# A change to a kernel

A Trainium2 kernel in raw Bass. Each change is traced through the code before it is run; then its result is given, and at the end why.

## The inputs

From the reference program:

~~~python
D_MODEL = 1024
BATCH = 1
SEQ = 256
DEPTH = 1
DEC_BATCH = 8
DEC_SEQ = 1
PAST_LEN = 2048
PAGE_SIZE = 128
D_CONV = D_MODEL // 2
CONV_GROUPS = 4
CONV_WIDTH = 3
D_REC = D_MODEL // 2
N_REC_HEADS = 4
HEAD_K = D_REC // N_REC_HEADS
HEAD_V = D_REC // N_REC_HEADS
D_MIX = D_CONV + D_REC
CHUNK = 64
N_META = 16
N_EXPERTS = 32
TOP_K = 4
D_FF = D_MODEL
SWIGLU_LIMIT = 7.0
SWIGLU_ALPHA = 1.702
EPS = 1e-5
SPLIT_SIZES = (D_CONV, D_CONV, D_CONV, D_REC, D_REC, D_REC, D_REC)
SPLIT_POINTS = tuple(int(p) for p in np.cumsum(SPLIT_SIZES)[:-1])
D_IN = sum(SPLIT_SIZES)
kernel_name = "hymba_conv_hgrn2_moe_step"
_drawn_inputs = setup_inputs
def setup_inputs(seed: int = 0) -> dict:
    key = jax.random.key(seed)
    ks = jax.random.split(key, 20)
    f32 = jnp.float32
    nrm = lambda k, shape, s: jax.random.normal(k, shape, f32) * s
    return {
        "x_prompt": nrm(ks[0], (BATCH, SEQ, D_MODEL), 1.0),
        "x_sample": nrm(ks[1], (DEC_BATCH, DEC_SEQ, D_MODEL), 1.0),
        "state_conv": nrm(ks[2], (DEPTH, DEC_BATCH, CONV_WIDTH - 1, D_CONV), 1.0),
        "state_rec": nrm(ks[3], (DEPTH, DEC_BATCH, N_REC_HEADS, HEAD_K, HEAD_V), 0.5),
        "meta_tokens": nrm(ks[4], (N_META, D_MODEL), 1.0),
        "norm_mix": 1.0 + nrm(ks[5], (DEPTH, D_MODEL), 0.02),
        "w_in": nrm(ks[6], (DEPTH, D_MODEL, D_IN), D_MODEL ** -0.5),
        "conv_w": nrm(ks[7], (DEPTH, CONV_WIDTH, D_CONV), CONV_WIDTH ** -0.5),
        "rec_lower_bound": nrm(ks[8], (DEPTH + 1, D_REC), 0.1),
        "rec_norm": 1.0 + nrm(ks[9], (DEPTH, D_REC), 0.02),
        "w_out": nrm(ks[10], (DEPTH, D_MIX, D_MODEL), D_MIX ** -0.5),
        "norm_ffn": 1.0 + nrm(ks[11], (DEPTH, D_MODEL), 0.02),
        "router_w": nrm(ks[12], (DEPTH, D_MODEL, N_EXPERTS), D_MODEL ** -0.5),
        "router_b": nrm(ks[13], (DEPTH, N_EXPERTS), 0.01),
        "expert_w1": nrm(ks[14], (DEPTH, N_EXPERTS, D_MODEL, 2 * D_FF), D_MODEL ** -0.5),
        "expert_b1": nrm(ks[15], (DEPTH, N_EXPERTS, 2 * D_FF), 0.01),
        "expert_w2": nrm(ks[16], (DEPTH, N_EXPERTS, D_FF, D_MODEL), D_FF ** -0.5),
        "expert_b2": nrm(ks[17], (DEPTH, N_EXPERTS, D_MODEL), 0.01),
        "norm_final": 1.0 + nrm(ks[18], (D_MODEL,), 0.02),
    }
def setup_inputs(seed=0):
    import zlib
    import numpy as np
    out = dict(_drawn_inputs(seed))
    spreads = {}
    factors = {'rec_norm': 2.934,
     'expert_b1': 8.0,
     'expert_b2': 8.0,
     'norm_final': 8.447,
     'router_b': 3.802}
    for name, (base, spread) in spreads.items():
        noise = np.random.default_rng([zlib.crc32(name.encode()), seed]).standard_normal(out[name].shape)
        drawn = base * np.exp(spread * noise) if base else spread * noise
        out[name] = __import__('jax').numpy.asarray(drawn.astype(out[name].dtype))
    for name, factor in factors.items():
        out[name] = (out[name] * factor).astype(out[name].dtype)
    return out
~~~

## The kernel

This version passes the check below. Parts that the changes do not touch are left out, as marked.

~~~python
import concourse.bass as bass
from concourse import mybir
from contextlib import ExitStack
F32 = mybir.dt.float32
BF16 = mybir.dt.bfloat16
U32 = mybir.dt.uint32
I32 = mybir.dt.int32
ALU = mybir.AluOpType
ACT = mybir.ActivationFunctionType
AX = mybir.AxisListType
P = 128
D = 1024
KT = D // P
HALF = D // 2
NS, NM, NP = 8, 16, 256
S0C, P0C = 0, NS + NM
TOK = NS + NM + NP
NT = NP + NS
HEADS = 4
E = 32
# ... lines 21 to 26 stand in the diff
ALPHA = 1.702
BG, CG, HV, QG, FX, IV, OG = range(7)
ORDER = [2, 0, 1]
TILE_COL = [P0C, P0C + P, 0]
TILE_ROWS = [P, P, NS + NM]
WIDE = [4 * P, 4 * P, P]
def bcast(ap, shape):
    return ap.to_broadcast(shape)
def build_step(nc, x_prompt, x_sample, state_conv, state_rec, meta_tokens, norm_mix, w_in, conv_w,
               rec_lower_bound, rec_norm, w_out, norm_ffn, router_w, router_b, expert_w1, expert_b1,
               expert_w2, expert_b2, norm_final,
               y_prompt, y_sample, new_conv_prompt, new_rec_prompt, new_conv_sample, new_rec_sample):
    ctx = ExitStack()
# ... lines 40 to 48 stand in the diff
            a = top[0]
            top[0] += n
            assert top[0] <= ARENA, top[0]
            return mem[:, a:a + n]
        ident = take(P)
# ... lines 54 to 61 left out
        lb2 = take(2 * 512)
        xT = take(KT * TOK)
        kk = take(3 * 512)
        logf = take(3 * 512)
        vtok = take(3 * 512)
        sog = take(2 * 512)
        kk_meta = take(512)
        qC = take(2 * 512)
        kkC = take(2 * 512)
        qS = take(HEADS * 32)
        kS = take(HEADS * NS)
        qhat = take(2 * 512)
        srec = take(2 * 512)
        bx = take(4 * TOK)
        ctmp = take(TOK)
# ... lines 77 to 82 stand in the diff
            return mem[:, ap.offset + at:ap.offset + at + n]
        spans3, blocks3 = cut(spans, P), cut(blocks, P)
        lb3, xT3, kk3, logf3, vtok3, sog3 = cut(lb2, 512), cut(xT, TOK), cut(kk, 512), cut(logf, 512), cut(vtok, 512), cut(sog, 512)
        qC3, kkC3, qS3, kS3, qhat3, srec3 = cut(qC, 512), cut(kkC, 512), cut(qS, 32), cut(kS, NS), cut(qhat, 512), cut(srec, 512)
# ... lines 87 to 99 left out
        rbrow = small[0:1, 40:72]
# ... lines 101 to 108 stand in the diff
        ex3 = cut(hi[:, 0:1024], 512)
        wl3 = cut(hi[:, 1024:2048], 512)
        sc3 = cut(hi[:, 2048:3072], 512)
# ... lines 112 to 124 left out
        h3 = cut(from_(kk, 3 * D), D)
        hn3 = cut(from_(vtok, 3 * D), D)
        hnT3 = cut(xT[:, 0:KT * NT], NT)
        gffn = qhat
        b2_sb = bx[0:E, 0:D]
        route = from_(spans, 2 * LEVELS * P)
# ... lines 131 to 136 left out
        comb3 = cut(route[:, 192:288], E)
        member3 = cut(route[:, 288:384], E)
        posm3 = cut(route[:, 384:480], E)
        iota32 = route[:, 480:512]
        iota64 = route[:, 512:576]
        row_valid = route[:, 576:579]
        member_b3 = cut(route[:, 580:628].bitcast(BF16), E)
        stack = route[:, 640:672]
        ones_b = route[:, 672:736].bitcast(BF16)
        strict_b = route[:, 736:800].bitcast(BF16)
        ones = route[:, 800:800 + P]
# ... lines 148 to 175 stand in the diff
        pool_const, pool_link, dve_link = [sem(n) for n in ("pool_const", "pool_link", "dve_link")]
        ident_sb, own_sb, fS_sb, s0f_sb, mixc_ps = [
            sem(n) for n in ("ident_sb", "own_sb", "fS_sb", "s0f_sb", "mixc_ps")]
        gains_ps, gains_sb, x_sq, rstd_x, xn_sb, xT_ps, xT_act, xT_dve, crow_ps, cT_sb = [
            sem(n) for n in ("gains_ps", "gains_sb", "x_sq", "rstd_x", "xn_sb", "xT_ps", "xT_act", "xT_dve",
                             "crow_ps", "cT_sb")]
        lb_sub, lb_exp = [sem(n) for n in ("lb_sub", "lb_exp")]
# ... lines 183 to 194 left out
        vdiag_sb, outer_ps, snew_sb, os_ps, os_sb = [
            sem(n) for n in ("vdiag_sb", "outer_ps", "snew_sb", "os_ps", "os_sb")]
        mix_ps, h_sb, h_sq, hrstd_act, hn_sb, hnT_ps, hnT_act, hnT_dve, logit_ps = [
            sem(n) for n in ("mix_ps", "h_sb", "h_sq", "hrstd_act", "hn_sb", "hnT_ps", "hnT_act", "hnT_dve",
                             "logit_ps")]
# ... lines 200 to 210 stand in the diff
        STEPS = [(c, l) for c in range(2) for l in range(LEVELS + 1)]
        PIECES = []
        for s, (c, l) in enumerate(STEPS):
# ... lines 214 to 229 left out
        def score_no(s):
# ... lines 231 to 242 stand in the diff
        def run_passes(eng, first, later):
            first(0)
            eng.wait_ge(max_sb, 1)
            most = eng.value_load(maxcount_i[0:1, 0:1], min_val=0, max_val=NT)
            with eng.If(most > CAP):
# ... lines 248 to 263 stand in the diff
                sp.dma_start(x3[:, i, :], x_prompt[0, i * P:(i + 1) * P, :]).then_inc(x_in[i], 16)
            sp.dma_start(x3[0:NS, 2, :], x_sample[:, 0, :]).then_inc(x_in[2], 16)
            sp.dma_start(x3[NS:NS + NM, 2, :], meta_tokens).then_inc(x_in[2], 16)
            sp.dma_start(w_sb[FX], w_group(FX)).then_inc(win_in[FX], 16)
            sp.dma_start(w_sb[IV], w_group(IV)).then_inc(win_in[IV], 16)
            sp.dma_start(w_sb[QG], w_group(QG)).then_inc(win_in[QG], 16)
# ... lines 270 to 276 left out
            sp.dma_start(w_sb[CG], w_group(CG)).then_inc(win_in[CG], 16)
            wout_v = w_out[0].rearrange("(t p) n -> p t n", p=P)
            sp.wait_ge(q_ps, HEADS)
# ... lines 280 to 301 stand in the diff
            sp.wait_ge(state_sb, 3)
            sp.dma_start(new_rec_prompt[0, 0].rearrange("h k v -> k h v"),
# ... lines 304 to 338 stand in the diff
            sp.wait_ge(fin_sb, 3)
            sp.dma_start(y_sample[:, 0, :], h3[0:NS, 2]).then_inc(out_done, 16)
            sp.wait_ge(conv_out, 32)
# ... lines 342 to 344 left out
        def _(pool):
            linked = [0]
            def link(ins):
                linked[0] += 1
                ins.then_inc(pool_link, 1)
                pool.wait_ge(pool_link, linked[0])
# ... lines 351 to 384 left out
            pool.tensor_tensor(vdiag.rearrange("p (b v) -> p b v", b=NS),
                               bcast(vtok3[:, 2, 0:P].unsqueeze(1), [P, NS, P]),
                               bcast(own.unsqueeze(2), [P, NS, P]), ALU.mult).then_inc(vdiag_sb, 1)
            pool.wait_ge(s0_in, 16 * HEADS)
            pool.wait_ge(fS_sb, 1)
# ... lines 390 to 395 stand in the diff
                pool.dma_start(h3[:, i], x_prompt[0, i * P:(i + 1) * P, :]).then_inc(xres_in, 16)
            pool.dma_start(h3[0:NS, 2], x_sample[:, 0, :]).then_inc(xres_in, 16)
            pool.wait_ge(o_ps, 2)
            pool.dma_start(gffn, norm_ffn[0].unsqueeze(0).to_broadcast([P, D])).then_inc(gffn_in, 16)
# ... lines 400 to 420 left out
            for g in range(4):
                last = keep(stack, ALU.not_equal, -32 * g, 1, [[-1, E]], 1.0)
# ... lines 423 to 429 stand in the diff
            act.dma_start(gain_rows[0:8, :], norm_mix[0].rearrange("(t p) -> t p", p=P)).then_inc(gain_in, 16)
# ... lines 431 to 443 left out
            for i in range(3):
                r = TILE_ROWS[i]
                act.activation(rstd[0:r, i:i + 1], ssq[0:r, i:i + 1], ACT.Sqrt, bias=eps_col[0:r],
                               scale=1.0 / D).then_inc(rstd_x, 1)
# ... lines 448 to 513 left out
            for n, i in enumerate(ORDER):
# ... lines 515 to 518 left out
                act.activation(hrstd[0:r, i:i + 1], hssq[0:r, i:i + 1], ACT.Sqrt, bias=eps_col[0:r],
                               scale=1.0 / D).then_inc(hrstd_act, 1)
            act.wait_ge(hnT_ps, 1)
            act.activation(hnT3[:, :, 2 * P:NT], ps[:, 3, 0:KT * NS].rearrange("p (t b) -> p t b", t=KT), ACT.Copy)
            for i in range(2):
                act.wait_ge(hnT_ps, i + 2)
                act.activation(hnT3[:, 0:4, i * P:(i + 1) * P],
                               ps[:, (0, 6)[i], :].rearrange("p (t b) -> p t b", t=4), ACT.Copy).then_inc(hnT_act, 1)
            act.wait_ge(logitT_ps, 1)
# ... lines 528 to 567 stand in the diff
            for i in range(3):
# ... lines 569 to 571 left out
                act.activation(fsq[0:r], h3[0:r, i], ACT.Square, accum_out=fssq[0:r, i:i + 1]).then_inc(h_sq, 1)
                act.wait_ge(h_sq, 3 + i + 1)
                act.activation(frstd[0:r, i:i + 1], fssq[0:r, i:i + 1], ACT.Sqrt, bias=eps_col[0:r],
                               scale=1.0 / D).then_inc(hrstd_act, 1)
        @block.vector
        def _(dve):
            linked = [0]
            def link(ins):
                linked[0] += 1
                ins.then_inc(dve_link, 1)
                dve.wait_ge(dve_link, linked[0])
# ... lines 583 to 610 left out
            for h in range(HEADS):
                rows = slice(32 * h, 32 * h + 32)
# ... lines 613 to 763 left out
            for n, i in enumerate(ORDER):
# ... lines 765 to 770 left out
                else:
                    left, right = h3[0:NS, 2, 0:HALF], h3[0:NS, 2, HALF:D]
# ... lines 773 to 808 left out
            link(dve.tensor_tensor(eq_all, eq_all, bcast(gate4.unsqueeze(3), [P, 3, TOPK, E]), ALU.mult))
            dve.tensor_reduce(comb3, eq_all.rearrange("p i j e -> p i e j"), AX.X, ALU.add).then_inc(comb_sb, 1)
            dve.wait_ge(pos_ps, 1)
# ... lines 812 to 876 stand in the diff
            dve.tensor_tensor(h3[0:NS, 2, HALF:D], h3[0:NS, 2, HALF:D], late0, ALU.add).then_inc(fin_sum, 1)
# ... lines 878 to 885 left out
        def _(pe):
            mm = pe.matmul
# ... lines 888 to 895 left out
            for i in range(3):
# ... lines 897 to 900 left out
                for t in range(KT):
                    r, at = TILE_ROWS[i], TILE_COL[i]
# ... lines 903 to 905 left out
            def rows_of(g, i, bank, done, first=False):
                at = TILE_COL[i]
# ... lines 908 to 1047 left out
            def mix_samples(first):
                for t in range(4):
                    for n in range(2):
                        k = t if first else 4 + t
                        at = 64 * (t % 2) + 32 * n
# ... lines 1053 to 1073 left out
            def turn_rows(n, i, bank):
# ... lines 1075 to 1079 left out
                last.then_inc(hnT_ps, 1)
            turn_rows(0, 2, 3)
            mix(1, False).then_inc(mix_ps, 1)
            turn_rows(1, 0, 0)
            turn_rows(2, 1, 6)
            pe.wait_ge(hnT_act, 2)
# ... lines 1086 to 1101 stand in the diff
            last.then_inc(logitT_ps, 1)
            pe.wait_ge(logitT_sb, 1)
            for i in range(3):
                r = [P, P, NS][i]
# ... lines 1106 to 1112 stand in the diff
                    mm(ps[:, 6, i * E:(i + 1) * E], strict_b if m == i else ones_b, member_b3[:, m],
                       start=(m == 0), stop=(m == i))
# ... lines 1115 to 1228 stand in the diff
          "expert_w2", "expert_b2", "norm_final"]
OUTPUT_SHAPES = [(1, NP, D), (NS, 1, D), (1, 1, 2, HALF), (1, 1, HEADS, P, P), (1, NS, 2, HALF),
                 (1, NS, HEADS, P, P)]
def kernel(**inputs):
# ... lines 1233 to 1239 stand in the diff
        arrays[f"in_{name}"] = a
        args.append(nc.dram_tensor(f"in_{name}", a.shape, mybir.dt.from_np(a.dtype), kind="ExternalInput").ap())
    for i, shape in enumerate(OUTPUT_SHAPES):
# ... lines 1243 to 1246 left out
~~~

## The check

Each version is built for the chip and then run in the instruction-level simulator with its race detector on. The run must end, and the outputs must be finite and agree with the reference within bounds. A version can fail by a data race, a semaphore race, a deadlock, NaN or inf, wrong values, a read of memory that it has not written, or a refusal by the build. The simulator fills memory that was never written with NaN and refuses most reads of bytes that still belong to an earlier tile. The race detector takes semaphore waits and drains, with what follows from them, as order. Queue order serves between TensorE's matmuls and transposes, except in the row-tile case below; on another engine it does not order a compute instruction's write after an earlier compute instruction's read, whatever the distance. It also counts as data races, when nothing orders them, two engines on one PSUM bank and 32-partition quadrant, reads included; two matmuls from different row tiles of one tiling mode into one bank and quadrant; and two Pool instructions in which different Q7 cores both read or both write the same 16 partitions, the cores being counted from each operand's start partition. A wait on an engine's compute instruction covers its earlier compute instructions. Most reads of SBUF or PSUM bytes last written under another tensor's name are refused, padding included.

## Change 1, to the kernel above

~~~diff
--- before.py
+++ after.py
@@ -21,6 +21,9 @@
 TOPK = 4
 CAP = 64
 PASSES = -(-NT // CAP)
+PAIRS = E // 2
+SLOTS = 16
+LOADS = 24
 LEVELS = 7
 EPS = 1e-5
 LIMIT = 7.0
@@ -40,9 +43,8 @@
     with ctx:
         def sem(name):
             return ctx.enter_context(nc.semaphore(name))
-        w1r = ctx.enter_context(nc.sbuf_tensor("w1r", [P, 8, 2048], F32))
-        w2r = ctx.enter_context(nc.sbuf_tensor("w2r", [P, 8, 2048], F32))
-        ARENA = 20440
+        ring = ctx.enter_context(nc.sbuf_tensor("ring", [P, SLOTS, 2048], F32))
+        ARENA = 23500
         mem = ctx.enter_context(nc.sbuf_tensor("mem", [P, ARENA], F32))
         top = [0]
         def take(n):
@@ -77,6 +79,8 @@
         cT = take(4 * 2 * NS)
         nconv = take(4 * (2 + 2 * NS))
         yT = take(KT * TOK)
+        b1_parts = take(1024).bitcast(BF16)
+        b1_raw = take(2048)
         def cut(ap, n):
             return ap.rearrange("p (a n) -> p a n", n=n)
         def from_(ap, n, at=0):
@@ -101,8 +105,8 @@
         maxcount = small[:, 72:73]
         maxcount_i = small[:, 73:74].bitcast(I32)
         decay_all = small[:, 80:88]
-        hi = w2r[:, 4:6, :].rearrange("p a n -> p (a n)")
-        lo = w2r[:, 6:8, :].rearrange("p a n -> p (a n)")
+        hi = ring[:, 12:14, :].rearrange("p a n -> p (a n)")
+        lo = ring[:, 8:10, :].rearrange("p a n -> p (a n)")
         x3 = cut(hi[:, 0:3072], D)
         xn3 = cut(lo[:, 0:3072], D)
         gain_rows = lo[0:24, 3072:3200]
@@ -148,28 +152,31 @@
         combT = route[0:E, 928:928 + NT]
         logitT = route[:, 1200:1200 + NT]
         eq_all = from_(qhat, 3 * TOPK * E).rearrange("p (i j e) -> p i j e", i=3, j=TOPK)
-        oh4 = from_(qhat, 2 * 3 * CAP, 384).rearrange("p (k i s) -> p k i s", k=2, i=3)
-        ohg4 = from_(srec, 2 * 3 * P).rearrange("p (k i s) -> p k i s", k=2, i=3)
-        ohgT = from_(kkC, NT)
-        late = from_(kkC, HALF, 384)
-        xg, xgT3 = from_(lb2, HALF), cut(from_(lb2, HALF, HALF), CAP)
-        b1r = from_(yT, 2048)[0:1, :]
-        glu, sig, lin, act = [from_(xT, 512, 512 * n) for n in range(4)]
-        actT3 = cut(from_(qC, HALF), P)
-        ysb = from_(qC, HALF, HALF)
+        def halves_of(ap):
+            return cut(ap.bitcast(BF16), D)
+        hn_hi_mid_lo = [halves_of(from_(qC, 1536)), halves_of(from_(yT, 1536)), halves_of(from_(b1_raw, 1536))]
+        oh5 = from_(bx, 2 * 192, 1024).bitcast(BF16).rearrange("p (k i e s) -> p k i e s", k=2, i=3, e=2)
+        ohg5 = from_(b1_raw, 2 * 384, 1536).rearrange("p (k i e s) -> p k i e s", k=2, i=3, e=2)
+        ohgT = route[:, 1464:1464 + NT]
+        late = from_(lb2, HALF, 512)
+        xgT4 = from_(xT, 2 * D).rearrange("p (k t s) -> p k t s", k=2, t=KT)
+        glu, sig, lin = [from_(vtok, D, D * n) for n in range(3)]
+        actT3 = cut(sig, P)
+        ysb = from_(qhat, D)
+        sel4 = from_(qS, 128)[0:96, :].bitcast(BF16).rearrange("p (k e s) -> p k e s", k=2, e=2)
         gfin = from_(bx, D)
-        fsq = from_(xT, D)
-        late0 = from_(xT, HALF, D)[0:NS, :]
+        fsq = glu
+        late0 = from_(sig, HALF)[0:NS, :]
         ps = ctx.enter_context(nc.psum_tensor("ps", [P, 8, 512], F32))
-        psA = ps[:, 0:2, :].rearrange("p a n -> p (a n)")
+        psA = ps[:, 0:4, :].rearrange("p a n -> p (a n)")
+        psY = ps[:, 4:6, :].rearrange("p a n -> p (a n)")
         x_in = [sem(f"x_in{i}") for i in range(3)]
         gain_in, lb_in, crow_in, s0_in, const_in, xres_in, gffn_in, b2_in, gfin_in = [
             sem(n) for n in ("gain_in", "lb_in", "crow_in", "s0_in", "const_in", "xres_in",
                              "gffn_in", "b2_in", "gfin_in")]
         win_in = [sem(f"win_in{g}") for g in range(7)]
         wout_in = [sem(f"wout_in{g}") for g in range(2)]
-        w1_in = [sem(f"w1_in{t}") for t in range(8)]
-        w2_in = [sem(f"w2_in{t}") for t in range(8)]
+        ring_in = [sem(f"ring_in{t}") for t in range(SLOTS)]
         b1_in = sem("b1_in")
         out_done, state_out, rec_out, conv_out = [
             sem(n) for n in ("out_done", "state_out", "rec_out", "conv_out")]
@@ -200,11 +207,11 @@
         logitT_ps, logitT_sb, gate_sub, gate_exp, member_sb, pos_ps, combT_ps, combT_sb, comb_sb, max_sb = [
             sem(n) for n in ("logitT_ps", "logitT_sb", "gate_sub", "gate_exp", "member_sb", "pos_ps", "combT_ps",
                              "combT_sb", "comb_sb", "max_sb")]
-        pos_moved, oh_sb, ohg_sb, xg_ps, xg_sb, xgT_ps, xgT_sb, ohgT_ps, ohgT_sb = [
-            sem(n) for n in ("pos_moved", "oh_sb", "ohg_sb", "xg_ps", "xg_sb", "xgT_ps", "xgT_sb", "ohgT_ps",
-                             "ohgT_sb")]
-        w1_used, w2_used, b1_used, glu_sb, sig_sb, lin_sb, gl_sb, act_sb, actT_ps, actT_sb, y_sb = [
-            sem(n) for n in ("w1_used", "w2_used", "b1_used", "glu_sb", "sig_sb", "lin_sb", "gl_sb", "act_sb",
+        pos_moved, oh_sb, ohg_sb, xgT_ps, xgT_sb, ohgT_ps, ohgT_sb, parts_sb, b1_sb = [
+            sem(n) for n in ("pos_moved", "oh_sb", "ohg_sb", "xgT_ps", "xgT_sb", "ohgT_ps", "ohgT_sb",
+                             "parts_sb", "b1_sb")]
+        a_ps, w_used, glu_sb, sig_sb, lin_sb, gl_sb, act_sb, actT_ps, actT_sb, y_sb = [
+            sem(n) for n in ("a_ps", "w_used", "glu_sb", "sig_sb", "lin_sb", "gl_sb", "act_sb",
                              "actT_ps", "actT_sb", "y_sb")]
         rows_ps, added, late_sb, fin_sum, fin_sb, route_const = [
             sem(n) for n in ("rows_ps", "added", "late_sb", "fin_sum", "fin_sb", "route_const")]
@@ -231,12 +238,10 @@
             return SCORES.index(("score", s))
         def w_group(g):
             return w_in[0].rearrange("(t p) n -> p t n", p=P)[:, :, g * 512:(g + 1) * 512]
-        def slots(ring, a):
+        def slots(a):
             return ring[:, a:a + 2, :].rearrange("p a n -> p (a n)")
-        w_sb = {g: cut(slots(ring, a), 512) for g, (ring, a) in {
-            FX: (w1r, 4), IV: (w2r, 0), QG: (w1r, 6), OG: (w2r, 2), BG: (w1r, 0), HV: (w1r, 2),
-            CG: (w1r, 4)}.items()}
-        wout_sb = [cut(slots(w1r, 6), D), cut(slots(w2r, 0), D)]
+        w_sb = {g: cut(slots(a), 512) for g, a in {FX: 6, IV: 14, QG: 10, OG: 0, BG: 2, HV: 4, CG: 6}.items()}
+        wout_sb = [cut(slots(10), D), cut(slots(14), D)]
         w1_v = expert_w1[0].rearrange("e (t p) n -> e t p n", p=P)
         w2_v = expert_w2[0].rearrange("e (r a p) n -> e r p a n", a=2, p=P)
         block = ctx.enter_context(nc.Block())
@@ -248,16 +253,19 @@
                 with eng.Fori(1, PASSES) as c:
                     with eng.If(most > c * CAP):
                         later(c)
-        def each_expert(eng, c, body, start=0):
-            with eng.Fori(start, E // 2 - 1) as i:
+        def each_pair(eng, c, body, start=0):
+            with eng.Fori(start, PAIRS // 2 - 1) as i:
                 for k in range(2):
                     body(c, i, k, False)
-            body(c, E // 2 - 1, 0, False)
-            body(c, E // 2 - 1, 1, True)
+            body(c, PAIRS // 2 - 1, 0, False)
+            body(c, PAIRS // 2 - 1, 1, True)
         def num(c, i, k):
-            return c * E + i * 2 + k
-        def use(c, i):
-            return c * (E // 2) + i
+            return c * PAIRS + i * 2 + k
+        def landed(eng, c, i, k, j):
+            pos = LOADS * k + j
+            slot = pos % SLOTS
+            eng.wait_ge(ring_in[slot], (c * (PAIRS // 2) + i) * 48 + 16 * (pos // SLOTS) + 16)
+            return slot
         @block.sync
         def _(sp):
             for i in range(2):
@@ -280,22 +288,21 @@
             sp.dma_start(wout_sb[0], wout_v[:, 0:4, :]).then_inc(wout_in[0], 16)
             sp.wait_ge(iv_ps, 3)
             sp.dma_start(wout_sb[1], wout_v[:, 4:8, :]).then_inc(wout_in[1], 16)
-            def load_w1(t, e):
-                sp.dma_start(w1r[:, t, :], w1_v[e, t]).then_inc(w1_in[t], 16)
-            def load_w2(k, r, e):
-                sp.dma_start(cut(w2r[:, 4 * k + r, :], D), w2_v[e, r]).then_inc(w2_in[4 * k + r], 16)
-            def load_b1(e):
-                sp.dma_start(b1r, expert_b1[0, e:e + 1, :] if isinstance(e, int)
-                             else expert_b1[0, bass.ds(e, 1), :]).then_inc(b1_in, 16)
+            def load(k, j, e):
+                slot = (LOADS * k + j) % SLOTS
+                if j < 16:
+                    sp.dma_start(ring[:, slot, :], w1_v[e, j // 2]).then_inc(ring_in[slot], 16)
+                else:
+                    sp.dma_start(cut(ring[:, slot, :], D), w2_v[e, (j - 16) // 2]).then_inc(ring_in[slot], 16)
             sp.wait_ge(og_ps, 3)
-            load_w2(0, 2, 0)
-            load_w2(0, 3, 0)
+            for j in range(2):
+                load(0, j, j % 2)
             sp.wait_ge(hv_ps, 4)
-            for t in range(4):
-                load_w1(t, 0)
+            for j in range(2, 6):
+                load(0, j, j % 2)
             sp.wait_ge(cg_ps, 4)
-            load_w1(4, 0)
-            load_w1(5, 0)
+            for j in range(6, 8):
+                load(0, j, j % 2)
             sp.wait_ge(snew_sb, 2 * HEADS)
             for h in range(HEADS):
                 sp.dma_start(new_rec_sample[0, :, h].rearrange("b k v -> k b v"), s0[:, h]).then_inc(state_out, 16)
@@ -304,35 +311,29 @@
                          srec3[:, 0].rearrange("p (h v) -> p h v", h=HEADS)).then_inc(rec_out, 16)
             sp.wait_ge(os_ps, HEADS)
             sp.wait_ge(state_out, 16 * HEADS)
-            load_w2(1, 2, 1)
-            load_w2(1, 3, 1)
+            for j in range(8, 10):
+                load(0, j, j % 2)
             sp.wait_ge(mixc_ps, 3)
-            load_w1(6, 0)
-            load_w1(7, 0)
+            for j in range(10, 12):
+                load(0, j, j % 2)
             sp.wait_ge(yrec_sb, 3)
-            load_w2(1, 0, 1)
-            load_w2(1, 1, 1)
+            for j in range(12, 14):
+                load(0, j, j % 2)
             sp.wait_ge(mix_ps, 3)
-            load_w2(0, 0, 0)
-            load_w2(0, 1, 0)
-            load_b1(0)
-            sp.wait_ge(b1_used, 1)
-            load_b1(1)
-            for t in range(8):
-                sp.wait_ge(w1_used, t + 1)
-                load_w1(t, 1)
-            def load(c, i, k, last):
+            for j in range(14, 16):
+                load(0, j, j % 2)
+            for j in range(16, LOADS):
+                sp.wait_ge(w_used, j - SLOTS + 1)
+                load(0, j, j % 2)
+            def load_pair(c, i, k, last):
                 n = num(c, i, k)
-                e = i * 2 + k
-                sp.wait_ge(b1_used, n)
-                load_b1(e)
-                for t in range(8):
-                    sp.wait_ge(w1_used, n * 8 - 7 + t)
-                    load_w1(t, e)
-                for r in range(4):
-                    sp.wait_ge(w2_used, n * 4 - 7 + r)
-                    load_w2(k, r, e)
-            run_passes(sp, lambda c: each_expert(sp, c, load, start=1), lambda c: each_expert(sp, c, load))
+                for j in range(LOADS):
+                    sp.wait_ge(w_used, n * LOADS + j - SLOTS + 1)
+                    load(k, j, i * 4 + 2 * k + j % 2)
+            def first_loads(c):
+                load_pair(c, 0, 1, False)
+                each_pair(sp, c, load_pair, start=1)
+            run_passes(sp, first_loads, lambda c: each_pair(sp, c, load_pair))
             for i in range(2):
                 sp.wait_ge(fin_sb, i + 1)
                 sp.dma_start(y_prompt[0, i * P:(i + 1) * P, :], h3[:, i]).then_inc(out_done, 16)
@@ -390,6 +391,15 @@
             for h in range(HEADS):
                 pool.tensor_tensor(s0[:, h], s0[:, h], bcast(fS3[:, h].unsqueeze(2), [P, NS, P]), ALU.mult)\
                     .then_inc(s0f_sb, 1)
+            for part in range(3):
+                pool.dma_start(b1_raw[32 * part:32 * part + 32, :], expert_b1[0]).then_inc(b1_in, 16)
+            pool.wait_ge(b1_in, 48)
+            link(pool.tensor_copy(b1_parts[0:96, :], b1_raw[0:96, :]))
+            link(pool.tensor_tensor(b1_raw[0:96, :], b1_raw[0:96, :], b1_parts[0:96, :], ALU.subtract))
+            pool.tensor_copy(b1_parts[32:64, :], b1_raw[32:64, :])
+            link(pool.tensor_copy(b1_parts[64:96, :], b1_raw[64:96, :]))
+            link(pool.tensor_tensor(b1_parts[64:96, :], b1_raw[64:96, :], b1_parts[64:96, :], ALU.subtract))
+            pool.memset(b1_raw[:, 0:1536], 0.0).then_inc(b1_sb, 1)
             pool.wait_ge(state_ps, 3)
             pool.wait_ge(outer_ps, 2 * HEADS)
             for i in range(2):
@@ -423,7 +433,18 @@
                 if g < 3:
                     link(last)
             last.then_inc(route_const, 1)
-            pool.wait_ge(rows_ps, 6)
+            pool.wait_ge(b1_sb, 1)
+            for n, i in enumerate(ORDER):
+                r = [P, P, NS][i]
+                hi_r, mid_r, lo_r = [hn_hi_mid_lo[i][0:r, part, :] for part in range(3)]
+                pool.wait_ge(mix_ps, 3)
+                pool.wait_ge(hn_sb, n + 1)
+                link(pool.tensor_copy(hi_r, hn3[0:r, i]))
+                pool.wait_ge(hnT_ps, n + 1)
+                link(pool.tensor_tensor(hn3[0:r, i], hn3[0:r, i], hi_r, ALU.subtract))
+                link(pool.tensor_copy(mid_r, hn3[0:r, i]))
+                pool.tensor_tensor(lo_r, hn3[0:r, i], mid_r, ALU.subtract).then_inc(parts_sb, 1)
+            pool.wait_ge(rows_ps, 3)
             pool.dma_start(gfin, norm_final.unsqueeze(0).to_broadcast([P, D])).then_inc(gfin_in, 16)
         @block.scalar
         def _(act):
@@ -528,40 +549,38 @@
             act.activation(logitT, ps[:, 2, 0:NT], ACT.Copy).then_inc(logitT_sb, 1)
             act.wait_ge(gate_sub, 1)
             act.activation(gate4, gate4, ACT.Exp).then_inc(gate_exp, 1)
-            def copy_xg(n):
-                act.wait_ge(xg_ps, n + 1)
-                act.activation(xg, ps[:, 2, :], ACT.Copy).then_inc(xg_sb, 1)
-            def copy_xgT(n):
-                act.wait_ge(xgT_ps, n + 1)
-                act.activation(xgT3.rearrange("p (a q) s -> p q a s", a=2),
-                               ps[:, 2, :].rearrange("p (q a s) -> p q a s", q=4, a=2), ACT.Copy)\
-                    .then_inc(xgT_sb, 1)
-            def expert(c, i, k, last):
+            def copy_xgT(n, k):
+                for half in range(2):
+                    act.wait_ge(xgT_ps, n * 2 + half + 1)
+                    act.activation(xgT4[:, k, 4 * half:4 * half + 4],
+                                   ps[:, 6 + half, :].rearrange("p (t s) -> p t s", t=4), ACT.Copy)\
+                        .then_inc(xgT_sb, 1)
+            def pair(c, i, k, last):
                 n = num(c, i, k)
-                act.wait_ge(glu_sb, n + 1)
-                act.activation(sig, glu, ACT.Sigmoid, scale=ALPHA).then_inc(sig_sb, 1)
+                for half in range(2):
+                    act.wait_ge(glu_sb, n * 2 + half + 1)
+                    at = slice(half * HALF, (half + 1) * HALF)
+                    act.activation(sig[:, at], glu[:, at], ACT.Sigmoid, scale=ALPHA).then_inc(sig_sb, 1)
+                if not last:
+                    copy_xgT(n + 1, 1 - k)
                 act.wait_ge(ohgT_ps, n + 1)
-                act.activation(ohgT, ps[:, 3, 0:NT], ACT.Copy).then_inc(ohgT_sb, 1)
-                if not last:
-                    copy_xg(n + 1)
-                act.wait_ge(actT_ps, n + 1)
-                act.activation(actT3, ps[:, 4, :].rearrange("p (c s) -> p c s", c=4), ACT.Copy)\
-                    .then_inc(actT_sb, 1)
-                if not last:
-                    copy_xgT(n + 1)
-                act.wait_ge(w2_used, n * 4 + 4)
-                act.activation(ysb, ps[:, 3, :], ACT.Copy).then_inc(y_sb, 1)
+                act.activation(ohgT, ps[:, 4, 0:NT], ACT.Copy).then_inc(ohgT_sb, 1)
+                for half in range(2):
+                    act.wait_ge(actT_ps, n * 2 + half + 1)
+                    act.activation(actT3[:, 4 * half:4 * half + 4],
+                                   ps[:, 6 + half, :].rearrange("p (t s) -> p t s", t=4), ACT.Copy)\
+                        .then_inc(actT_sb, 1)
+                act.wait_ge(w_used, n * LOADS + LOADS)
+                act.activation(ysb, psY, ACT.Copy).then_inc(y_sb, 1)
             def first_pass(c):
-                act.wait_ge(conv_out, 32)
-                copy_xg(0)
-                copy_xgT(0)
+                act.wait_ge(parts_sb, 3)
+                copy_xgT(0, 0)
                 act.wait_ge(combT_ps, 1)
                 act.activation(combT, ps[0:E, 5, 0:NT], ACT.Copy).then_inc(combT_sb, 1)
-                each_expert(act, c, expert)
+                each_pair(act, c, pair)
             def later_pass(c):
-                copy_xg(c * E)
-                copy_xgT(c * E)
-                each_expert(act, c, expert)
+                copy_xgT(c * PAIRS, 0)
+                each_pair(act, c, pair)
             run_passes(act, first_pass, later_pass)
             act.wait_ge(fin_sum, 1)
             act.activation(late0, late[CAP:CAP + NS, :], ACT.Copy).then_inc(late_sb, 1)
@@ -812,65 +831,76 @@
             pos = ps[:, 6, 0:3 * E].rearrange("p (i e) -> p i e", e=E)
             link(dve.scalar_tensor_tensor(posm3, pos, 1.0, member3, ALU.add, ALU.mult))
             link(dve.tensor_scalar(posm3, posm3, -1.0, None, ALU.add))
-            def one_hots(n, k, e):
-                col = bass.ds(e, 1)
-                dve.tensor_tensor(oh4[:, k], bcast(posm3[:, :, col], [P, 3, CAP]),
-                                  bcast(iota64.unsqueeze(1), [P, 3, CAP]), ALU.is_equal).then_inc(oh_sb, 1)
+            def one_hots(n, k, p):
+                def of_pair(ap3):
+                    return bcast(ap3[:, :, bass.ds(p * 2, 2)].unsqueeze(3), [P, 3, 2, CAP])
+                dve.tensor_copy(sel4[:, k], bcast(stack[0:96, bass.ds(p * 2, 2)].unsqueeze(2), [96, 2, CAP]))
+                dve.tensor_tensor(oh5[:, k], of_pair(posm3),
+                                  bcast(iota64.unsqueeze(1).unsqueeze(1), [P, 3, 2, CAP]), ALU.is_equal)\
+                    .then_inc(oh_sb, 1)
                 dve.wait_ge(oh_sb, n + 1)
-                for half in range(2):
-                    last = dve.tensor_tensor(ohg4[:, k, :, CAP * half:CAP * half + CAP], oh4[:, k],
-                                             bcast(comb3[:, :, col], [P, 3, CAP]), ALU.mult)
-                last.then_inc(ohg_sb, 1)
+                dve.tensor_tensor(ohg5[:, k], oh5[:, k], of_pair(comb3), ALU.mult).then_inc(ohg_sb, 1)
             def add_rows(nth):
                 dve.wait_ge(rows_ps, nth * 3 + 1)
-                dve.tensor_tensor(h3[:, 0], h3[:, 0], ps[:, 6:8, :].rearrange("p a n -> p (a n)"), ALU.add)\
+                dve.tensor_tensor(h3[0:NS, 2, 0:HALF], h3[0:NS, 2, 0:HALF], ps[0:NS, 5, :], ALU.add)
+                dve.tensor_tensor(late[CAP:CAP + NS, :], late[CAP:CAP + NS, :], ps[CAP:CAP + NS, 5, :], ALU.add)\
                     .then_inc(added, 1)
-                dve.wait_ge(rows_ps, nth * 3 + 2)
-                dve.tensor_tensor(h3[:, 1], h3[:, 1], ps[:, 4:6, :].rearrange("p a n -> p (a n)"), ALU.add)\
-                    .then_inc(added, 1)
-                dve.wait_ge(rows_ps, nth * 3 + 3)
-                dve.tensor_tensor(h3[0:NS, 2, 0:HALF], h3[0:NS, 2, 0:HALF], ps[0:NS, 3, :], ALU.add)
-                dve.tensor_tensor(late[CAP:CAP + NS, :], late[CAP:CAP + NS, :], ps[CAP:CAP + NS, 3, :], ALU.add)\
-                    .then_inc(added, 1)
-            def expert(c, i, k, last, adds="before"):
+                for m in range(2):
+                    dve.wait_ge(rows_ps, nth * 3 + 2 + m)
+                    dve.tensor_tensor(h3[:, m], h3[:, m],
+                                      ps[:, 2 * m:2 * m + 2, :].rearrange("p a n -> p (a n)"), ALU.add)\
+                        .then_inc(added, 1)
+            def pair(c, i, k, last, adds=True, first=False):
                 n = num(c, i, k)
                 if not last:
-                    if adds != "first":
+                    if not first:
                         dve.wait_ge(ohgT_ps, n)
                     one_hots(n + 1, 1 - k, i * 2 + k + 1)
-                if adds == "before":
+                if not first:
+                    dve.wait_ge(y_sb, n)
+                for half in range(2):
+                    at = slice(half * HALF, (half + 1) * HALF)
+                    if half == 0:
+                        dve.wait_ge(a_ps, n + 1)
+                    else:
+                        dve.wait_ge(w_used, n * LOADS + 16)
+                    dve.tensor_scalar(glu[:, at], psA[:, half * D:(half + 1) * D:2], LIMIT, None, ALU.min)\
+                        .then_inc(glu_sb, 1)
+                    dve.tensor_scalar(lin[:, at], psA[:, half * D + 1:(half + 1) * D:2], -LIMIT, LIMIT, ALU.max,
+                                      ALU.min).then_inc(lin_sb, 1)
+                for half in range(2):
+                    at = slice(half * HALF, (half + 1) * HALF)
+                    dve.wait_ge(lin_sb, n * 2 + half + 1)
+                    dve.scalar_tensor_tensor(lin[:, at], lin[:, at], 1.0, glu[:, at], ALU.add, ALU.mult)\
+                        .then_inc(gl_sb, 1)
+                for half in range(2):
+                    at = slice(half * HALF, (half + 1) * HALF)
+                    dve.wait_ge(gl_sb, n * 2 + half + 1)
+                    dve.wait_ge(sig_sb, n * 2 + half + 1)
+                    dve.tensor_tensor(lin[:, at], lin[:, at], sig[:, at], ALU.mult).then_inc(act_sb, 1)
+                if adds:
                     add_rows(n)
-                if adds == "two":
-                    add_rows(0)
-                    dve.wait_ge(added, 3)
-                    add_rows(1)
-                dve.wait_ge(w1_used, n * 8 + 8)
-                dve.tensor_scalar(glu, psA[:, 0:D:2], LIMIT, None, ALU.min).then_inc(glu_sb, 1)
-                dve.tensor_scalar(lin, psA[:, 1:D:2], -LIMIT, LIMIT, ALU.max, ALU.min).then_inc(lin_sb, 1)
-                dve.wait_ge(lin_sb, n + 1)
-                dve.scalar_tensor_tensor(lin, lin, 1.0, glu, ALU.add, ALU.mult).then_inc(gl_sb, 1)
-                dve.wait_ge(gl_sb, n + 1)
-                dve.wait_ge(sig_sb, n + 1)
-                dve.tensor_tensor(act, lin, sig, ALU.mult).then_inc(act_sb, 1)
             def first_pass(c):
                 dve.wait_ge(rec_out, 16)
+                dve.wait_ge(conv_out, 32)
                 one_hots(0, 0, 0)
                 link(dve.tensor_reduce(maxcount, ps[:, 6, 3 * E:4 * E], AX.X, ALU.max))
                 dve.tensor_copy(maxcount_i, maxcount).then_inc(max_sb, 1)
                 link(dve.memset(late[CAP:CAP + NS, :], 0.0))
-                expert(c, 0, 0, False, adds="first")
-                expert(c, 0, 1, False, adds="two")
-                each_expert(dve, c, expert, start=1)
-                add_rows(E)
+                dve.wait_ge(parts_sb, 3)
+                pair(c, 0, 0, False, first=True)
+                pair(c, 0, 1, False)
+                each_pair(dve, c, pair, start=1)
+                add_rows(PAIRS)
             def later_pass(c):
-                dve.wait_ge(ohgT_ps, c * E)
+                dve.wait_ge(ohgT_ps, c * PAIRS)
                 dve.tensor_scalar(posm3, posm3, -float(CAP), None, ALU.add).then_inc(pos_moved, 1)
                 dve.wait_ge(pos_moved, c)
-                one_hots(c * E, 0, 0)
-                expert(c, 0, 0, False, adds="none")
-                expert(c, 0, 1, False)
-                each_expert(dve, c, expert, start=1)
-                add_rows(c * E + E)
+                one_hots(c * PAIRS, 0, 0)
+                pair(c, 0, 0, False, adds=False)
+                pair(c, 0, 1, False)
+                each_pair(dve, c, pair, start=1)
+                add_rows(c * PAIRS + PAIRS)
             run_passes(dve, first_pass, later_pass)
             dve.memset(small[:, 91:92], 0.0).then_inc(fin_sum, 1)
             dve.wait_ge(late_sb, 1)
@@ -1086,16 +1116,6 @@
             pe.wait_ge(hnT_dve, 2)
             pe.wait_ge(const_in, 32)
             pe.wait_ge(route_const, 1)
-            order = [(0, 0), (1, 0), (0, 1), (1, 1)]
-            def bias(half, n2):
-                col = half * D + n2 * 512
-                return mm(psA[64 * half:64 * half + 64, n2 * 512:(n2 + 1) * 512], ones[0:1, 0:CAP],
-                          b1r[:, col:col + 512], start=True, stop=False)
-            def biases(n):
-                pe.wait_ge(b1_in, n * 16 + 16)
-                for half, n2 in order:
-                    last = bias(half, n2)
-                last.then_inc(b1_used, 1)
             for t in range(KT):
                 g = t % 4
                 last = mm(ps[32 * g:32 * g + 32, 2, 0:NT], router3[:, t], hnT3[:, t], start=(t < 4), stop=(t >= 4))
@@ -1106,7 +1126,6 @@
                 out = ps[0:r, 7, i * E:(i + 1) * E]
                 mm(out, ones[0:1, 0:r], rbrow, start=True, stop=False)
                 mm(out, logitT[:, i * P:i * P + r], stack, start=False, stop=True).then_inc(logit_ps, 1)
-            biases(0)
             pe.wait_ge(member_sb, 1)
             for i in range(3):
                 for m in range(i + 1):
@@ -1115,114 +1134,114 @@
             for m in range(3):
                 last = mm(ps[:, 6, 3 * E:4 * E], ones_b, member_b3[:, m], start=(m == 0), stop=(m == 2))
             last.then_inc(pos_ps, 1)
-            def pick(n, k):
+            def gather(n, k):
                 pe.wait_ge(oh_sb, n + 1)
-                for i in range(3):
-                    r = [P, P, NS][i]
-                    for half in range(2):
-                        last = mm(ps[64 * half:64 * half + 64, 2, :], oh4[0:r, k, i],
-                                  hn3[0:r, i, half * HALF:(half + 1) * HALF], start=(i == 0), stop=(i == 2))
-                last.then_inc(xg_ps, 1)
-            def turn(n):
-                pe.wait_ge(xg_sb, n + 1)
-                for q in range(4):
-                    last = pe.transpose(ps[:, 2, q * P:(q + 1) * P], xg[:, q * P:(q + 1) * P], ident)
-                last.then_inc(xgT_ps, 1)
-            def expert(c, i, k, last, adds="before"):
+                for t in range(KT):
+                    out = ps[:, 6 + t // 4, (t % 4) * P:(t % 4 + 1) * P]
+                    for m in range(3):
+                        for part in range(3):
+                            last = mm(out, hn_hi_mid_lo[m][:, part, t * P:(t + 1) * P],
+                                      oh5[:, k, m].rearrange("p e s -> p (e s)"),
+                                      start=(m == 0 and part == 0), stop=(m == 2 and part == 2))
+                    if t % 4 == 3:
+                        last.then_inc(xgT_ps, 1)
+            def bias(k):
+                for b in range(4):
+                    mm(ps[:, b, :], sel4[:, k].rearrange("p e s -> p (e s)"),
+                       b1_parts[0:96, b * 512:(b + 1) * 512], start=True, stop=False)
+            def rows(m, left, right):
+                r = [P, P, NS][m]
+                for half in range(2):
+                    to = ps[:, 2 * m + half, :] if m < 2 else ps[CAP * half:CAP * half + NS, 5, :]
+                    last = mm(to, left[:, m * P:m * P + r], right[:, half * HALF:(half + 1) * HALF],
+                              start=True, stop=True)
+                last.then_inc(rows_ps, 1)
+            def rows_of_y(n):
+                pe.wait_ge(y_sb, n)
+                for m in (2, 0, 1):
+                    rows(m, ohgT, ysb)
+            def rows_of_b2():
+                pe.wait_ge(b2_in, 16)
+                pe.wait_ge(combT_sb, 1)
+                for m in (2, 0, 1):
+                    rows(m, combT, b2_sb)
+            def pair(c, i, k, last, adds="y"):
                 n = num(c, i, k)
-                pe.wait_ge(xgT_sb, n + 1)
+                if adds == "y":
+                    pe.wait_ge(added, n * 3)
+                if adds == "none":
+                    pe.wait_ge(added, n * 3 + 3)
+                bias(k)
+                pe.wait_ge(xgT_sb, n * 2 + 2)
                 for t in range(KT):
-                    pe.wait_ge(w1_in[t], n * 16 + 16)
-                    for half, n2 in order:
-                        col = half * D + n2 * 512
-                        done = mm(psA[64 * half:64 * half + 64, n2 * 512:(n2 + 1) * 512],
-                                  xgT3[:, t], w1r[:, t, col:col + 512], start=False, stop=(t == KT - 1))
-                    done.then_inc(w1_used, 1)
-                    if t < 3 and adds == "before":
-                        y_rows(n, t, n)
-                    if t < 3 and adds == "two":
-                        y_rows(0, t, n)
-                    if 3 <= t < 6 and adds == "two":
-                        if t == 3:
-                            pe.wait_ge(added, 3)
-                        rows(1, t - 3, lambda half: combT, lambda half: b2_sb[:, half * HALF:(half + 1) * HALF])
+                    slot = [landed(pe, c, i, k, 2 * t + e) for e in range(2)]
+                    for b in range(4):
+                        for e in range(2):
+                            done = mm(ps[CAP * e:CAP * e + CAP, b, :], xgT4[:, k, t, CAP * e:CAP * e + CAP],
+                                      ring[:, slot[e], b * 512:(b + 1) * 512], start=False, stop=(t == KT - 1))
+                            if b == 3:
+                                done.then_inc(w_used, 1)
+                        if t == KT - 1 and b == 1:
+                            done.then_inc(a_ps, 1)
+                if not last:
+                    gather(n + 1, 1 - k)
+                pe.wait_ge(lin_sb, n * 2 + 2)
+                if adds == "y":
+                    rows_of_y(n)
+                if adds == "b2":
+                    rows_of_b2()
                 pe.wait_ge(ohg_sb, n + 1)
-                if adds != "first":
-                    pe.wait_ge(added, n * 3 + 3)
+                if adds == "none":
+                    pe.wait_ge(y_sb, n)
                 for m in range(3):
                     r = [P, P, NS][m]
-                    done = pe.transpose(ps[:, 3, m * P:m * P + r], ohg4[0:r, k, m], ident[0:r, 0:r])
+                    done = pe.transpose(ps[:, 4, m * P:m * P + r], ohg5[0:r, k, m].rearrange("p e s -> p (e s)"),
+                                        ident[0:r, 0:r])
                 done.then_inc(ohgT_ps, 1)
                 if not last:
-                    pick(n + 1, 1 - k)
-                pe.wait_ge(act_sb, n + 1)
-                for q in range(4):
-                    done = pe.transpose(ps[:, 4, q * P:(q + 1) * P], act[:, q * P:(q + 1) * P], ident)
-                done.then_inc(actT_ps, 1)
-                pe.wait_ge(actT_sb, n + 1)
+                    pe.wait_ge(xgT_sb, n * 2 + 4)
+                for half in range(2):
+                    pe.wait_ge(act_sb, n * 2 + half + 1)
+                    for q in range(4):
+                        done = pe.transpose(ps[:, 6 + half, q * P:(q + 1) * P],
+                                            lin[:, (4 * half + q) * P:(4 * half + q + 1) * P], ident)
+                    done.then_inc(actT_ps, 1)
                 pe.wait_ge(ohgT_sb, n + 1)
-                if not last:
-                    pe.wait_ge(b1_in, n * 16 + 32)
+                pe.wait_ge(added, n * 3 + 1)
                 for t in range(KT):
+                    if t % 4 == 0:
+                        pe.wait_ge(actT_sb, n * 2 + t // 4 + 1)
                     if t % 2 == 0:
-                        pe.wait_ge(w2_in[4 * k + t // 2], use(c, i) * 16 + 16)
+                        slot = [landed(pe, c, i, k, 16 + t + e) for e in range(2)]
                     for half in range(2):
-                        col = (t % 2) * D + half * HALF
-                        done = mm(ps[64 * half:64 * half + 64, 3, :],
-                                  actT3[:, t % 4, 64 * (t // 4):64 * (t // 4) + 64],
-                                  w2r[:, 4 * k + t // 2, col:col + HALF], start=(t == 0), stop=(t == KT - 1))
-                    if t % 2:
-                        done.then_inc(w2_used, 1)
-                    if t < 4 and not last:
-                        done = bias(*order[t])
-                        if t == 3:
-                            done.then_inc(b1_used, 1)
-                if not last:
-                    turn(n + 1)
-            def rows(nth, m, left, right):
-                r = [P, P, NS][m]
-                out = [ps[:, 6:8, :], ps[:, 4:6, :]][m] if m < 2 else None
-                for half in range(2):
-                    to = out[:, half] if m < 2 else ps[CAP * half:CAP * half + NS, 3, :]
-                    last = mm(to, left(half)[:, m * P:m * P + r], right(half), start=True, stop=True)
-                last.then_inc(rows_ps, 1)
-            def y_rows(nth, m, before):
-                if m == 0:
-                    pe.wait_ge(y_sb, before)
-                if adds_before(nth):
-                    if m == 0:
-                        pe.wait_ge(added, nth * 3 - 2)
-                    if m == 1:
-                        pe.wait_ge(added, nth * 3)
-                rows(nth, m, lambda half: ohgT[64 * half:64 * half + 64], lambda half: ysb[64 * half:64 * half + 64])
-            def adds_before(nth):
-                return not isinstance(nth, int) or nth > 0
-            def rows_after(nth):
-                for m in range(3):
-                    y_rows(nth, m, nth)
+                        for e in range(2):
+                            col = (t % 2) * D + half * HALF
+                            done = mm(ps[CAP * e:CAP * e + CAP, 4 + half, :], actT3[:, t, CAP * e:CAP * e + CAP],
+                                      ring[:, slot[e], col:col + HALF], start=(t == 0), stop=(t == KT - 1))
+                            if t % 2 and half:
+                                done.then_inc(w_used, 1)
             def first_pass(c):
-                pick(0, 0)
-                turn(0)
+                pe.wait_ge(b1_sb, 1)
+                pe.wait_ge(parts_sb, 3)
+                pe.wait_ge(max_sb, 1)
+                gather(0, 0)
                 pe.wait_ge(comb_sb, 1)
                 for i in range(3):
                     r = [P, P, NS][i]
                     last = pe.transpose(ps[0:E, 5, i * P:i * P + r], comb3[0:r, i], ident[0:r, 0:r])
                 last.then_inc(combT_ps, 1)
-                expert(c, 0, 0, False, adds="first")
-                pe.wait_ge(b2_in, 16)
-                pe.wait_ge(combT_sb, 1)
-                pe.wait_ge(max_sb, 1)
-                expert(c, 0, 1, False, adds="two")
-                each_expert(pe, c, expert, start=1)
-                rows_after(E)
+                pair(c, 0, 0, False, adds="b2")
+                pair(c, 0, 1, False)
+                each_pair(pe, c, pair, start=1)
+                pe.wait_ge(added, PAIRS * 3)
+                rows_of_y(PAIRS)
             def later_pass(c):
-                pick(c * E, 0)
-                turn(c * E)
-                biases(c * E)
-                expert(c, 0, 0, False, adds="none")
-                expert(c, 0, 1, False)
-                each_expert(pe, c, expert, start=1)
-                rows_after(c * E + E)
+                gather(c * PAIRS, 0)
+                pair(c, 0, 0, False, adds="none")
+                pair(c, 0, 1, False)
+                each_pair(pe, c, pair, start=1)
+                pe.wait_ge(added, (c + 1) * PAIRS * 3)
+                rows_of_y(c * PAIRS + PAIRS)
             run_passes(pe, first_pass, later_pass)
 INPUTS = ["x_prompt", "x_sample", "state_conv", "state_rec", "meta_tokens", "norm_mix", "w_in", "conv_w",
           "rec_lower_bound", "rec_norm", "w_out", "norm_ffn", "router_w", "router_b", "expert_w1", "expert_b1",
@@ -1233,7 +1252,7 @@
     import numpy as np
     import concourse.bacc as bacc
     from concourse.bass_utils import run_bass_kernel_spmd
-    nc = bacc.Bacc("TRN2", target_bir_lowering=False, num_devices=1)
+    nc = bacc.Bacc("TRN2", target_bir_lowering=False, num_devices=1, dynamic_dma_scratch_size=4096)
     arrays, args = {}, []
     for name in INPUTS:
         a = np.ascontiguousarray(inputs[name])
~~~

### Trace

1. Hunks, in order.
- PAIRS=16, SLOTS=16, LOADS=24.
- w1r/w2r become one `ring`; ARENA is 23500.
- Takes `b1_parts` and `b1_raw` are added; hi is ring 12:14 and lo is 8:10.
- Aliases move: hn parts in qC/yT/b1_raw, oh5 in bx+1024, ohg5 in b1_raw+1536, xgT4 in xT, glu/sig/lin in vtok, ysb in qhat, late in lb2, ohgT in route.
- Semaphores become ring_in[16], a_ps, w_used, parts_sb and b1_sb.
- Weight groups get new slots; `each_pair`, `landed` and the SP loads are rewritten.
- Pool splits b1 and hn into bf16 parts.
- ACT, DVE and PE loops run two experts at a time: A in banks 0-3, Y in 4-5, gather and the `lin` transposes in 6-7.
- The DMA scratch size is 4096.

2. Space. The ring is 16·2048·4 = 131072 B and mem is 23500·4 = 94000 B, 225072 B together. The Trainium skill's SBUF page gives 224 KiB active less the descriptor scratch: 229376 − 4096 = 225280, so at most 208 B remain. The old pair left at most 229376 − 16384 − 212832 = 160 B and passes, so any small extra reserve, at most that, still fits.

3. Does any alias leave its space? ohg5 has 768 columns from b1_raw+1536, ending 256 past b1_raw, the last take. The printed takes, with spans and blocks, sum to 22432, so the unseen takes may use 812 before ohg5 passes 23500. Those lines are left out; nothing printed exceeds it. oh5 ends at bx+1408: 1120 bx, 280 ctmp, 8 columns of cT. The hn parts take 1536 in qC+kkC, 1536 of 2240 in yT and 1536 of b1_raw. ohgT ends at route column 1728 of 1792. Each remains inside tensor `mem`, so no other name is involved.

4. Early ring slots. OG 0-1 is freed by og_ps, BG/HV 2-5 by hv_ps, CG 6-7 by cg_ps, lo 8-9 by os_ps and state_out, wout0 10-11 by mixc_ps, hi 12-13 by yrec_sb, and wout1 14-15 by mix_ps. Each load j=0..15 follows the same event that freed the corresponding old region.

5. Ring arithmetic. Load g = 24n+j waits `w_used` ≥ g−15, the release of load g−16. PE increments in load order: w1 by (t,e) at b==3, then w2 by (odd t, half 1, e). For n=0, j=16 needs 1; n=1, j=0 needs 9; n=15, j=23 needs 368 of 384. `landed` has 48 counts per two pairs: k=1, j=0 is pos 24, slot 8, count 48i+32. Slot 8 has pos 8, 24 and 40, reaching 16, 32 and 48. Expert 4i+2k+j%2 equals two times pair 2i+k plus e. A slot's next DMA follows PE's use, so two never share its semaphore in flight.

6. Pool b1 work. Does a shifted start partition let a different Q7 core touch pending bytes? The [0:96] copy and subtract are linked before `b1_raw[32:64]` is read. The unlinked [32:64] copy precedes a [64:96] copy on disjoint partitions, and that link covers both. The last subtract is linked before the memset. hi, mid and lo land at partitions 0, 32 and 64. `stack` has ones at 32g+e, so sel4 sums all three with K=96.

7. hn parts. Pool waits mix_ps 3, after which PE has finished with yT, qC and kkC, then hn_sb n+1; the in-place subtract waits hnT_ps n+1, after the transpose read. Tile 2 writes only 8 rows; are rows 8-127 NaN in gather? `pool.memset(b1_raw[:, 0:1536], 0.0)` zeroes them, and oh5 from a comparison is 0 or 1.

8. DVE's first one_hots stands before `dve.wait_ge(parts_sb, 3)`. Could its ohg5 write hit b1_raw columns 1536+ that Pool still reads? DVE already waited pos_ps; PE waited route_const; Pool raises that after its whole b1 block. The same chain covers DVE's new read of `stack`. ctmp and cT follow `conv_out`. The glu/lin writes over hn3 follow parts_sb.

9. PSUM, pair 0. gather writes banks 6-7 after max_sb, which covers the pos, count and logit reads. bias writes 0-3 with start=True on all 128 partitions, so later start=False matmuls add. The PSUM page says first_mm clears bits, not data, so the four gather groups in one bank keep finished columns. The e halves of A and Y lie in distinct quadrants.

10. Pair n, banks. DVE reads 0-1 after a_ps while PE writes 2-3, and reads 2-3 after w_used 24n+16. rows_of_y needs lin_sb 2n+2 before reusing 0-3 and y_sb n before bank 5. ohgT goes into bank 4 after that same y_sb. actT enters 6-7 only after xgT_sb 2n+4. w2 writes bank 4 after ohgT_sb and bank 5 after `added` 3n+1, which is the first add since rows run in order 2, 0, 1. The next bias needs added 3(n+1). No two engines meet in one bank.

11. Does the aliasing of actT3 onto sig break? ACT overwrites sig half h after actT_ps, which follows act_sb of that half, DVE's read. The next sigmoid follows ACT's wait for w_used 24n+24, after PE read actT3. lin is rewritten after y_sb n, past its transposes. oh5, ohg5 and sel4 slot 1−k is rewritten after ohgT_ps n, past gather, bias and transpose n−1. Repeated adds into h3 are ordered because rows(n) follows PE's wait on added 3n.

12. Waiting cycles. In pair 1 PE needs added 3; DVE gives it at the end of pair 0 after b2 rows, which PE issues before asking for act_sb. DVE needs y_sb n only after issuing one_hots(n+1), so gather is not blocked. At the end PE waits added 48, writes rows 16, and add_rows(16) reaches 51. A second pass n=16 waits 51 and skips adding; n=17 expects rows_ps 52. Counts agree, with no cycle.

13. Operands. Gather and bias pair bf16 with bf16, w1 and w2 fp32 with fp32. Pool touches only SBUF. one_hots uses three free dimensions, as eq_all does. `gfin` replaces b2_sb after rows_ps 3, all b2 rows. Three bf16 parts keep nearly fp32 values.

14. Forecast: a pass. The riskiest new access is the ohg5 write over b1_raw before the parts wait, closed by `pe.wait_ge(route_const, 1)` ahead of pos_ps. The residual risk is ohg5's 256-column overhang against unseen takes.

Verdict before the run: it passes the check (chance of passing: 80 in 100).

### Result

The version passed the check. It also gave the right result on a Trainium2 chip.

## Why change 1 passed

A near version failed with a data race:

~~~text
PsumBankConflict: PSUM bank conflict (core 0): PE WRITE(ps) and the earlier DVE READ(ps) both use PSUM bank 0, partitions 0-31, and nothing orders them: the earlier instruction is DVE instruction #450 and engine PE is only synchronized with DVE instructions through #449.
Prior Instruction I-2651 : DVE TensorTensor wait:S[rows_ps]>=47 out=[dt.float32@mem_set+5976:[[23500, 128], [1, 1024]]] in=[dt.float32@mem_set+5976:[[23500, 128], [1, 1024]], dt.float32@ps_set:[[4096, 128], [1, 1024]]] op=AluOpType.add  update:S[added]++1
[cut]
~~~

From that version to this one:

~~~diff
--- before.py
+++ after.py
@@ -1234,4 +1234,5 @@
                 pair(c, 0, 1, False)
                 each_pair(pe, c, pair, start=1)
+                pe.wait_ge(added, PAIRS * 3)
                 rows_of_y(PAIRS)
             def later_pass(c):
@@ -1240,4 +1241,5 @@
                 pair(c, 0, 1, False)
                 each_pair(pe, c, pair, start=1)
+                pe.wait_ge(added, (c + 1) * PAIRS * 3)
                 rows_of_y(c * PAIRS + PAIRS)
             run_passes(pe, first_pass, later_pass)
~~~

The place most easily broken is the end of a pass, where PE leaves the pair loop and issues `rows_of_y(PAIRS)`. That call writes row tile 0 into PSUM banks 0 and 1. DVE reads the same banks in the third add of `add_rows(15)`, after its wait `nth * 3 + 2 + m` = 47 with m = 0.

Inside the loop the next pair's `pe.wait_ge(added, n * 3)` holds PE back. After pair 15 there is no next pair. The last wait on `added` there is `pe.wait_ge(added, n * 3 + 1)`, which is 46 and covers, of `add_rows(15)`, only the two bank 5 adds. `y_sb` 16 comes from ACT after `w_used` 384, and that chain includes no later add.

The near version lacked the end waits. Its message fits: the prior instruction waits for `rows_ps` 47, and PE is synchronized only through #449, likely the add that raised `added` to 46. The message does not name the line of the PE write, but after the wait for 46 PE's next write to bank 0 is in `rows_of_y(PAIRS)`. `pe.wait_ge(added, PAIRS * 3)` demands 48, so all four adds of `add_rows(15)`, which raise `added` three times, are finished. The second added line does the same for later passes; the message shows no later pass.

The rule is the checker's bank-and-quadrant rule. The Trainium skill's PSUM page gives the same hazard as a hardware error, reads included.

The trace in hindsight. The forecast was right. Step 12 decided it with "At the end PE waits added 48", but treated the wait as a count. Neither it nor step 10 said that the wait keeps banks 0-3 from DVE's last adds, and step 14 ranked another access as riskiest.



Step 3's open doubt can be closed. The message puts `h3` tile 0, at the start of `kk`, at column 5976; with `spans` and `blocks` before it, printed takes give 5184, so unseen ones use 792, under 812. `ohg5` then ends at 23480 of 23500. The pass settles the tight fit of step 2 for the build. Steps 4, 6 and 7 rest partly on left-out lines.

To carry over. When a loop's body opens with the wait that frees a PSUM bank for the previous trip, check that the code after the last trip, which writes the same bank, carries that wait itself or one from which it follows.
